# A change to a kernel

A Trainium2 kernel in Tile. Each change is traced through the code before it is run; then its result is given, and at the end why.

## The inputs

From the reference program:

~~~python
D_MODEL = 1024
BATCH = 1
SEQ = 1024
DEPTH = 1
PLE_DIM = 256
D_FF = 2816
SSM_GROUP_CH = 16
SSM_GROUPS = 32
D_SSM = SSM_GROUPS * SSM_GROUP_CH
SSM_STATE = 64
GMLP_HEADS = 8
GMLP_HEAD_DIM = 64
D_GMLP = GMLP_HEADS * GMLP_HEAD_DIM
CHUNK = 128
D_IN = D_SSM + 2 * D_GMLP + 2 * D_MODEL
LN_EPS = 1e-5
DEEPNORM_ALPHA = (2.0 * DEPTH) ** 0.25
DEEPNORM_BETA = (8.0 * DEPTH) ** -0.25
kernel_name = "hybrid_s5_gmlp_macaron_deepnorm"
_first_inputs = setup_inputs
_narrow_inputs = setup_inputs
~~~

The reference program's inputs, by name, type and shape:

~~~text
x: float32 [1, 1024, 1024]
p: float32 [1, 1, 1024, 256]
ffn1_w_in: float32 [1, 1024, 5632]
ffn1_w_out: float32 [1, 2816, 1024]
ln1_g: float32 [1, 1024]
ln1_b: float32 [1, 1024]
mix_w_in: float32 [1, 1024, 3584]
ssm_lambda_re: float32 [1, 32, 64]
ssm_lambda_im: float32 [1, 32, 64]
ssm_log_dt: float32 [1, 32]
ssm_b_re: float32 [1, 32, 64, 16]
ssm_b_im: float32 [1, 32, 64, 16]
ssm_c_re: float32 [1, 32, 16, 64]
ssm_c_im: float32 [1, 32, 16, 64]
ssm_d: float32 [1, 512]
ssm_glu_w: float32 [1, 512, 512]
ssm_glu_b: float32 [1, 512]
gmlp_ln_g: float32 [1, 512]
gmlp_ln_b: float32 [1, 512]
gmlp_w_s: float32 [1, 8, 128, 128]
gmlp_b_s: float32 [1, 8, 128]
up_a: float32 [1, 512, 1024]
up_b: float32 [1, 512, 1024]
mix_w_out: float32 [1, 1024, 1024]
ln2_g: float32 [1, 1024]
ln2_b: float32 [1, 1024]
ffn2_w_in: float32 [1, 1024, 5632]
ffn2_w_out: float32 [1, 2816, 1024]
ln3_g: float32 [1, 1024]
ln3_b: float32 [1, 1024]
ple_w_proj: float32 [1, 256, 1024]
ple_w_gate: float32 [1, 1024, 1024]
~~~

## The kernel

This version passes the check below. Parts that the changes do not touch are left out, as marked.

~~~python
import math
from contextlib import ExitStack
import concourse.bass as bass
import concourse.tile as tile
from concourse import mybir
from concourse.masks import make_identity
from concourse._compat import with_exitstack
F32 = mybir.dt.float32
F32R = mybir.dt.float32r
I32 = mybir.dt.int32
AF = mybir.ActivationFunctionType
ALU = mybir.AluOpType
PSUM = bass.MemoryType.PSUM
DRAM = bass.MemoryType.DRAM
P = 128
T = 1024
D = 1024
NT = T // P
# ... lines 19 to 24 stand in the diff
NS = 64
QS = 8
NCK = T // QS
DS = NG * CH
HEADS = 8
HD = 64
CHUNK = 128
# ... lines 32 to 37 stand in the diff
def hybrid_layer(ctx, tc, t, out):
    nc = tc.nc
    DVE, ACT, POOL, PE = nc.vector, nc.scalar, nc.gpsimd, nc.tensor
# ... lines 41 to 47 stand in the diff
    dram = ctx.enter_context(tc.tile_pool(name="dram", bufs=1, space=DRAM))
    def bank(name):
        return ps.tile([P, 512], F32, name=name, tag="mm")
    def tbank(name):
        return pst.tile([P, 512], F32, name=name, tag="tr")
# ... lines 53 to 58 stand in the diff
        unit_at[key] = len(units)
        units.append((key, pieces))
    def cols(w, c0, n):
        return w[:, c0:c0 + n].rearrange("(k p) c -> p k c", p=P)
    def ffn_units(nm, w_in, w_out):
        def io(f):
            add_unit((nm, "g", f), [(0, 1024, cols(w_in, f * P, P))])
            add_unit((nm, "u", f), [(0, 1024, cols(w_in, FF + f * P, P))])
        def oo(f):
            add_unit((nm, "o", f), [(0, 1024, w_out[f * P:(f + 1) * P, :])])
        for step in ffn_steps():
            if step[0] == "h":
                io(step[1])
            else:
                for f in step[1]:
# ... lines 74 to 80 stand in the diff
            if gi < len(groups) and f > groups[gi][-1]:
                steps.append(("o", groups[gi]))
                gi += 1
        while gi < len(groups):
            steps.append(("o", groups[gi]))
            gi += 1
        return steps
# ... lines 88 to 92 left out
    ffn_units("f1", w1i, w1o)
    for nm, c0 in (("zv", 2 * DS), ("za", 0), ("zu", DS)):
        for q in range(4):
            add_unit((nm, q), [(0, 1024, wm[q * 256:(q + 1) * 256, c0:c0 + 512].rearrange("(k p) c -> p k c", p=P))])
# ... lines 97 to 109 stand in the diff
            m = step[1]
            add_unit(("up", m), [(0, 512, cols(upa, m * P, P)), (512, 512, cols(upb, m * P, P))])
        else:
            for m in step[1]:
                add_unit(("mo", m), [(0, 1024, wmo[m * P:(m + 1) * P, :])])
    ffn_units("f2", w2i, w2o)
    for dh in range(2):
        for q in range(4):
# ... lines 118 to 139 stand in the diff
        hi, lo = made.pop(key)
        v = lambda a: a.rearrange("p (k c) -> p k c", c=inner)
        return v(hi), v(lo)
    ident = const.tile([P, P], F32, name="ident")
    make_identity(nc, ident)
    def load_ln(p, g, b, n, nm):
        gt = p.tile([P, n], F32, name=f"lng_{nm}", tag="lng")
        bt = p.tile([P, n], F32, name=f"lnb_{nm}", tag="lnb")
# ... lines 148 to 153 stand in the diff
        st = small.tile([P, 2, 6], F32, name=f"st_{nm}", tag="st")
        for i in range(nst):
            DVE.bn_stats(out=st[:, i, :], in_=y[:, i * 512:(i + 1) * 512])
# ... lines 157 to 176 stand in the diff
            for i in range(4):
                k = 4 * q + i
                PE.transpose(tb[:, i * P:(i + 1) * P], src[:, k * P:(k + 1) * P], ident)
# ... lines 180 to 191 stand in the diff
        for si, step in enumerate(steps):
            if step[0] == "h":
                f = step[1]
                wg, wu = unit((nm, "g", f), P), unit((nm, "u", f), P)
                gt = gp.tile([P, 2, T], F32R, name=f"g_{nm}_{f}", tag="g")
# ... lines 197 to 202 stand in the diff
                    sg = tmp.tile([P, 512], F32, name=f"sg_{nm}_{f}_{h}", tag="sg")
                    ACT.activation(out=sg, in_=pg, func=AF.Silu)
# ... lines 205 to 210 stand in the diff
                             after if si == len(steps) - 1 else None, f"{nm}_{fs[0]}")
                first = False
    def out_products(pairs, xa, first, after, nm):
        for tt in range(NT):
            ts_ = slice(tt * P, (tt + 1) * P)
            for dh in range(2):
                ds_ = slice(dh * 512, (dh + 1) * 512)
                po = bank(f"po_{nm}_{tt}_{dh}")
                three(po, [((g[:, 0, ts_], g[:, 1, ts_]), (w[0][:, 0, ds_], w[1][:, 0, ds_])) for g, w in pairs])
                if first:
                    DVE.scalar_tensor_tensor(out=xa[:, tt, ds_], in0=xa[:, tt, ds_], scalar=ALPHA, in1=po,
                                             op0=ALU.mult, op1=ALU.add)
                else:
# ... lines 224 to 266 stand in the diff
        wsn = wraw_p.tile([P, 1024], F32, name="wsn", tag="raw").rearrange("p (h s) -> p h s", s=CHUNK)
# ... lines 268 to 349 stand in the diff
    ab_stack = ExitStack()
    ab_p = ab_stack.enter_context(pool("ab", side="right"))
    yah = ab_p.tile([P, 4, T], F32R, name="yah")
    yal = ab_p.tile([P, 4, T], F32R, name="yal")
    ybh = ab_p.tile([P, 4, T], F32R, name="ybh")
    ybl = ab_p.tile([P, 4, T], F32R, name="ybl")
    for h in range(2):
        for j in range(4):
            tb = tbank(f"yb_{h}_{j}")
            for i in range(4):
                PE.transpose(tb[:, i * P:(i + 1) * P], u[:, 4 * h + i, j * P:(j + 1) * P], ident)
            hs = slice(h * 512, (h + 1) * 512)
# ... lines 362 to 372 stand in the diff
        steps = up_steps()
        for si, step in enumerate(steps):
            if step[0] == "h":
                m = step[1]
                w = unit(("up", m), P)
                mt = gp.tile([P, 2, T], F32R, name=f"mix_{m}", tag="g")
                mixed[m] = mt
                for h in range(2):
                    hs = slice(h * 512, (h + 1) * 512)
                    sg = tmp.tile([P, 2, 512], F32, name=f"sgm_{m}_{h}", tag="sg")
                    nc.sync.dma_start(out=sg, in_=sig_d[m, h])
                    pb, pa = bank(f"pub_{m}_{h}"), bank(f"pua_{m}_{h}")
                    three(pb, [((w[0][:, 4 + k, :], w[1][:, 4 + k, :]), (ybh[:, k, hs], ybl[:, k, hs])) for k in range(4)])
                    three(pa, [((w[0][:, k, :], w[1][:, k, :]), (yah[:, k, hs], yal[:, k, hs])) for k in range(4)])
                    DVE.tensor_tensor(out=sg[:, 1, :], in0=sg[:, 1, :], in1=pb, op=ALU.mult)
                    DVE.tensor_tensor(out=sg[:, 0, :], in0=sg[:, 0, :], in1=pa, op=ALU.mult)
                    DVE.tensor_tensor(out=sg[:, 0, :], in0=sg[:, 0, :], in1=sg[:, 1, :], op=ALU.add)
                    split(mt[:, 0, hs], mt[:, 1, hs], sg[:, 0, :])
            else:
                ms = step[1]
                last = si == len(steps) - 1
                if last:
                    ab_stack.close()
                    xt_p = ctx.enter_context(pool("xt2", side="right"))
                    xh = xt_p.tile([P, KD, T], F32R, name="xh2")
# ... lines 398 to 432 stand in the diff
                three(pp, [((pth[:, k, ts_], ptl[:, k, ts_]), (wp[0][:, k, :], wp[1][:, k, :])) for k in range(2)])
                sg = tmp.tile([P, 512], F32, name=f"ple_{dh}_{tt}", tag="sg")
                ACT.activation(out=sg, in_=pg, func=AF.Sigmoid)
# ... lines 436 to 445 stand in the diff
    with pool("sprm") as sp:
        w = sp.tile([P, 40, NP_], F32, name="sprm_w")
        used = [0]
        def new():
            used[0] += 1
            return w[:, used[0] - 1, :]
        def tt(op, a, b, o=None):
            o = new() if o is None else o
            DVE.tensor_tensor(out=o, in0=a, in1=b, op=op)
            return o
        def tsc(a, s1, op0, s2=None, op1=None, o=None):
            o = new() if o is None else o
            if op1 is None:
# ... lines 459 to 462 left out
        def stt(a, s, b, op0, op1, o=None):
            o = new() if o is None else o
            DVE.scalar_tensor_tensor(out=o, in0=a, scalar=s, in1=b, op0=op0, op1=op1)
            return o
        mul = lambda a, b, o=None: tt(ALU.mult, a, b, o)
        add = lambda a, b, o=None: tt(ALU.add, a, b, o)
        sub = lambda a, b, o=None: tt(ALU.subtract, a, b, o)
        lre, lim, ldt = new(), new(), new()
        nc.gpsimd.dma_start(out=lre, in_=t["ssm_lambda_re"][0].rearrange("(t a) p -> (a p) t", a=2),
                            allow_slow_non_contiguous=True)
        nc.gpsimd.dma_start(out=lim, in_=t["ssm_lambda_im"][0].rearrange("(t a) p -> (a p) t", a=2),
                            allow_slow_non_contiguous=True)
        ldt_v = t["ssm_log_dt"][0].rearrange("(t a) -> a t", a=2)
# ... lines 476 to 481 stand in the diff
            keep_ = used[0]
            res = new()
            x = tsc(x, -170.0, ALU.max, 170.0, ALU.min)
            n = rint(tsc(x, 1.4426950408889634, ALU.mult))
            r = stt(n, -0.693359375, x, ALU.mult, ALU.add)
            r = stt(n, 2.12194440e-4, r, ALU.mult, ALU.add, r)
            q = tsc(r, 1.0 / 5040, ALU.mult)
            for c in (1.0 / 720, 1.0 / 120, 1.0 / 24, 1.0 / 6, 0.5, 1.0):
                stt(q, c, r, ALU.add, ALU.mult, q)
            tsc(q, 1.0, ALU.add, o=q)
            n1 = rint(tsc(n, 0.5, ALU.mult))
            n2 = sub(n, n1)
            for m in (n1, n2):
                e = new()
                tsc(m, 127.0, ALU.add, 8388608.0, ALU.mult, e.bitcast(I32))
                mul(q, e, q)
# ... lines 498 to 501 left out
        mag = exp(mul(lre, dt))
        th = mul(lim, dt)
# ... lines 504 to 515 left out
        tsc(c_, 1.0, ALU.add, o=c_)
# ... lines 517 to 529 left out
        pr, pi = pw[:, 0], pw[:, 1]
# ... lines 531 to 537 left out
        while n < QS:
            shp = [P, NP_, n]
            x1, x2 = big[:, 0, :, 0:n], big[:, 1, :, 0:n]
# ... lines 541 to 550 left out
        m8 = keep("mag8", [P, NP_])
# ... lines 552 to 557 left out
        for lev in range(-3, 7):
# ... lines 559 to 562 left out
            else:
                mul(cr, cr, b1)
                mul(ci, ci, b2)
                sub(b1, b2, orr)
                stt(cr, 2.0, ci, ALU.mult, ALU.mult, oi)
            mul(orr, orr, b1)
            mul(oi, oi, b2)
            add(b1, b2, b1)
            tsc(b1, -0.5, ALU.mult, 1.5, ALU.add, b1)
            mul(orr, b1, orr)
            mul(oi, b1, oi)
            cr, ci = orr, oi
        nr = tsc(ar, -1.0, ALU.add)
        den = mul(lre, lre)
        d2 = mul(lim, lim)
        add(den, d2, den)
        DVE.reciprocal(out=den, in_=den)
        q1, q2 = mul(nr, lre), mul(ai, lim)
        add(q1, q2, q1)
        cfr = mul(q1, den, q1)
        q3 = mul(ai, lre, q2)
# ... lines 584 to 592 stand in the diff
        cfi_b = cfi.unsqueeze(2).to_broadcast(shp)
        mul(cfr_b, bl[:, 0], bb[:, 0])
        mul(cfi_b, bl[:, 1], bb[:, 1])
        sub(bb[:, 0], bb[:, 1], bb[:, 0])
        mul(cfr_b, bl[:, 1], bb[:, 1])
# ... lines 598 to 623 stand in the diff
    pw, bb, ct, rot, m8, dm = (par[k] for k in ("pw", "bb", "ct", "rot", "mag8", "dm"))
    wt = sp.tile([P, 2 * SL, 2, P], F32, name="ssm_wt")
    ca = sp.tile([P, 2, SL, 2, QS, CH], F32, name="ssm_ca")
    cbd = sp.tile([P, 2, SL, 2, CH], F32, name="ssm_cbd")
    dmat = sp.tile([P, QS, SG * CH], F32, name="ssm_dmat")
    for z in (wt, ca, cbd, dmat):
        POOL.memset(z, 0.0)
    for sl in range(NG // SG):
        t0 = sl * SL
        tsl = slice(t0, t0 + SL)
        def tmp(nm, n=SL * P):
            return sp.tile([P, n], F32, name=f"ssm_{nm}_{sl}", tag=nm)
        def cmul(eng, or_, oi, ar, ai, br, bi, x1, x2, conj=False):
            eng.tensor_tensor(out=x1, in0=ar, in1=br, op=ALU.mult)
            eng.tensor_tensor(out=x2, in0=ai, in1=bi, op=ALU.mult)
            eng.tensor_tensor(out=or_, in0=x1, in1=x2, op=ALU.add if conj else ALU.subtract)
            eng.tensor_tensor(out=x1, in0=ai, in1=br, op=ALU.mult)
            eng.tensor_tensor(out=x2, in0=ar, in1=bi, op=ALU.mult)
            eng.tensor_tensor(out=oi, in0=x1, in1=x2, op=ALU.subtract if conj else ALU.add)
        shp = [P, SL, QS, CH]
        v4 = lambda a: a.rearrange("p (t s i) -> p t s i", t=SL, i=CH)
        px1, px2 = tmp("px1"), tmp("px2")
# ... lines 646 to 648 left out
        pr, pi = pw[:, 0, tsl, 0:QS], pw[:, 1, tsl, 0:QS]
        cmul(POOL, v4(qm[:, 0, :]), v4(qm[:, 1, :]), bc_s(pr), bc_s(pi), bc_i(bb[:, 0, tsl, :]), bc_i(bb[:, 1, tsl, :]),
             v4(px1), v4(px2))
        tb = tbank(f"ssm_wt_{sl}")
        for ri in range(2):
# ... lines 654 to 657 left out
        for a in range(2):
            hs = slice(a * NS, (a + 1) * NS)
            ACT.copy(out=wt[:, :, a, hs], in_=tv[:, :, hs])
        pr, pi = pw[:, 0, tsl, 1:QS + 1], pw[:, 1, tsl, 1:QS + 1]
        for a in range(2):
            hp = slice(a * NS, (a + 1) * NS)
            ACT.copy(out=cbd[hp, 0, :, a, :], in_=ct[hp, 0, tsl, :])
            ACT.mul(out=cbd[hp, 1, :, a, :], in_=ct[hp, 1, tsl, :], mul=-1.0)
        ctr, cti = bc_i(ct[:, 0, tsl, :]), bc_i(ct[:, 1, tsl, :])
        POOL.tensor_tensor(out=v4(px1), in0=bc_s(pr), in1=ctr, op=ALU.mult)
        POOL.tensor_tensor(out=v4(px2), in0=bc_s(pi), in1=cti, op=ALU.mult)
        for a in range(2):
            hp = slice(a * NS, (a + 1) * NS)
            POOL.tensor_tensor(out=ca[hp, 0, :, a, :, :], in0=v4(px1)[hp], in1=v4(px2)[hp], op=ALU.subtract)
        POOL.tensor_tensor(out=v4(px1), in0=bc_s(pi), in1=ctr, op=ALU.mult)
        POOL.tensor_tensor(out=v4(px2), in0=bc_s(pr), in1=cti, op=ALU.mult)
        POOL.tensor_tensor(out=px1, in0=px1, in1=px2, op=ALU.add)
        for a in range(2):
            hp = slice(a * NS, (a + 1) * NS)
            ACT.mul(out=ca[hp, 1, :, a, :, :], in_=v4(px1)[hp], mul=-1.0)
        kb = tbank(f"ssm_k_{sl}")
        for tl in range(SL):
            o = kb[:, tl * 2 * CH:(tl + 1) * 2 * CH]
            for ri in range(2):
                PE.matmul(o, lhsT=qm[:, ri, tl * P:(tl + 1) * P], rhs=cbd[:, ri, tl].rearrange("p a i -> p (a i)"),
                          start=(ri == 0), stop=(ri == 1))
        kt = tmp("kt", SG * CH)
        ACT.copy(out=kt, in_=kb[:, 0:SG * CH])
# ... lines 686 to 692 stand in the diff
        er, ei = v3(e[:, 0, :]), v3(e[:, 1, :])
        for ri, o in ((0, er), (1, ei)):
            DVE.tensor_copy(out=o[:, :, 0:1], in_=rot[:, ri, 0, tsl].unsqueeze(2))
        n = 1
        for lev in range(7):
            s3 = [P, SL, n]
            rr = rot[:, 0, lev, tsl].unsqueeze(2).to_broadcast(s3)
            rim = rot[:, 1, lev, tsl].unsqueeze(2).to_broadcast(s3)
# ... lines 701 to 739 stand in the diff
        "ffn2_w_in", "ffn2_w_out", "ln3_g", "ln3_b", "ple_w_proj", "ple_w_gate"]
def kernel(**inputs):
    import numpy as _np
    import concourse.bacc as _bacc
    import concourse.tile as _tile
    from concourse import mybir as _mybir
    from concourse.bass_utils import run_bass_kernel_spmd as _run
    nc = _bacc.Bacc("TRN2", target_bir_lowering=False, num_devices=1)
    arrays, aps = {}, {}
    for name in _INS:
        a = _np.ascontiguousarray(inputs[name])
# ... lines 751 to 757 stand in the diff
~~~

## The check

Each version is built for the chip and then run in the instruction-level simulator with its race detector on. The run must end, and the outputs must be finite and agree with the reference within bounds. A version can fail by a data race, a semaphore race, a deadlock, NaN or inf, wrong values, a read of memory that it has not written, or a refusal by the build. The simulator fills memory that was never written with NaN and refuses most reads of bytes that still belong to an earlier tile. Tile gives a tile its slot at its first write; tiles of one tag take their slots in the order in which the code first writes them, while other ready work may be reordered; a deadlock over slots is found when the kernel is built.

## Change 1, to the kernel above

~~~diff
--- before.py
+++ after.py
@@ -19,6 +19,7 @@
 KD = D // P
 FF = 2816
 NF = FF // P
+LGRP = 4
 FGRP = 2
 NG = 32
 CH = 16
@@ -32,6 +33,7 @@
 EPS = 1e-5
 ALPHA = 2.0 ** 0.25
 WBUFS = 5
+RAWBUFS = 2
 AHEAD = 3
 MAGIC = 12582912.0
 @with_exitstack
@@ -41,7 +43,7 @@
     def pool(name, bufs=1, side="left", **kw):
         return tc.tile_pool(name=name, bufs=bufs, side=side, **kw)
     const = ctx.enter_context(pool("const"))
-    wraw_p = ctx.enter_context(pool("wraw", 2))
+    wraw_p = ctx.enter_context(pool("wraw", RAWBUFS))
     wsp_p = ctx.enter_context(pool("wsp", WBUFS))
     ps = ctx.enter_context(tc.tile_pool(name="ps", bufs=6, space=PSUM))
     pst = ctx.enter_context(tc.tile_pool(name="pst", bufs=2, space=PSUM))
@@ -53,6 +55,22 @@
     def split(hi, lo, src):
         ACT.copy(out=hi, in_=src)
         DVE.tensor_sub(out=lo, in0=src, in1=hi.bitcast(F32))
+    pe_us = [0.0]
+    put_off = []
+    def defer(us, key, fn):
+        put_off.append((pe_us[0] + us, key, fn))
+    def run_due(due):
+        i = 0
+        while i < len(put_off):
+            if due(put_off[i]):
+                put_off.pop(i)[2]()
+                i = 0
+            else:
+                i += 1
+    def tick():
+        run_due(lambda e: e[0] <= pe_us[0])
+    def need(*keys):
+        run_due(lambda e: e[1] in keys)
     units, unit_at = [], {}
     made = {}
     def add_unit(key, pieces):
@@ -74,7 +92,7 @@
                     oo(f)
     def ffn_steps():
         steps, done = [], 0
-        groups = [list(range(i, min(i + FGRP, NF))) for i in range(0, NF, FGRP)]
+        groups = [list(range(i, i + FGRP)) for i in range(0, NF - LGRP, FGRP)] + [list(range(NF - LGRP, NF))]
         gi = 0
         for f in range(NF):
             steps.append(("h", f))
@@ -97,13 +115,15 @@
     for m in range(KD):
         for nm, c0 in (("ga", 3 * DS), ("gb", 3 * DS + D)):
             add_unit((nm, m), [(0, 1024, cols(wm, c0 + m * P, P))])
+    for q in range(2):
+        add_unit(("gl", q), [(0, 1024, t["ssm_glu_w"][0][q * 256:(q + 1) * 256, :].rearrange("(k p) c -> p k c", p=P))])
     def up_steps():
         steps = []
         for m in range(KD):
             steps.append(("h", m))
-            if m >= 2 and m % 2 == 0:
+            if m in (2, 4):
                 steps.append(("o", [m - 2, m - 1]))
-        steps.append(("o", [KD - 2, KD - 1]))
+        steps.append(("o", list(range(4, KD))))
         return steps
     for step in up_steps():
         if step[0] == "h":
@@ -118,22 +138,28 @@
             add_unit(("pg", dh, q), [(0, 1024, wpg[q * 256:(q + 1) * 256, dh * 512:(dh + 1) * 512]
                                       .rearrange("(k p) c -> p k c", p=P))])
         add_unit(("pp", dh), [(0, 1024, wpp[:, dh * 512:(dh + 1) * 512].rearrange("(k p) c -> p k c", p=P))])
-    next_unit = [0]
-    def make_units(upto):
-        while next_unit[0] <= min(upto, len(units) - 1):
-            i = next_unit[0]
-            key, pieces = units[i]
+    loaded = []
+    def load_units(upto):
+        while len(loaded) <= min(upto, len(units) - 1):
+            i = len(loaded)
             raw = wraw_p.tile([P, 1024], F32, name=f"wr{i}", tag="raw")
-            for o, n, src in pieces:
+            for o, n, src in units[i][1]:
                 dst = raw[:, o:o + n]
                 if len(src.shape) == 3:
                     dst = dst.rearrange("p (k c) -> p k c", c=src.shape[2])
                 nc.sync.dma_start(out=dst, in_=src)
+            loaded.append(raw)
+    n_split = [0]
+    def make_units(upto):
+        while n_split[0] <= min(upto, len(units) - 1):
+            i = n_split[0]
+            load_units(i)
             hi = wsp_p.tile([P, 1024], F32R, name=f"wh{i}", tag="hi")
             lo = wsp_p.tile([P, 1024], F32R, name=f"wl{i}", tag="lo")
-            split(hi, lo, raw)
-            made[key] = (hi, lo)
-            next_unit[0] += 1
+            split(hi, lo, loaded[i])
+            made[units[i][0]] = (hi, lo)
+            n_split[0] += 1
+            load_units(i + RAWBUFS)
     def unit(key, inner):
         i = unit_at[key]
         make_units(i + AHEAD)
@@ -148,6 +174,7 @@
         nc.gpsimd.dma_start(out=gt, in_=g[0].partition_broadcast(P))
         nc.gpsimd.dma_start(out=bt, in_=b[0].partition_broadcast(P))
         return gt, bt
+    RS = POOL
     small = ctx.enter_context(pool("small", 3))
     def layer_norm(y, n, gb, nm):
         nst = n // 512
@@ -157,20 +184,17 @@
         mv = small.tile([P, 2], F32, name=f"mv_{nm}", tag="mv")
         DVE.bn_aggr(out=mv, in_=st[:, :nst, :].rearrange("p a b -> p (a b)"))
         r = small.tile([P, 4], F32, name=f"rs_{nm}", tag="rs")
-        v, h, yv, tt_ = r[:, 0:1], r[:, 1:2], r[:, 2:3], r[:, 3:4]
-        DVE.tensor_scalar(out=v, in0=mv[:, 1:2], scalar1=EPS, scalar2=None, op0=ALU.add)
-        DVE.tensor_scalar(out=h, in0=v, scalar1=-0.5, scalar2=None, op0=ALU.mult)
-        DVE.tensor_scalar(out=tt_.bitcast(I32), in0=v.bitcast(I32), scalar1=1, scalar2=None,
-                          op0=ALU.logical_shift_right)
-        DVE.tensor_scalar(out=yv.bitcast(I32), in0=tt_.bitcast(I32), scalar1=-1.0, scalar2=float(0x5F3759DF),
-                          op0=ALU.mult, op1=ALU.add)
-        for _ in range(4):
-            DVE.tensor_tensor(out=tt_, in0=yv, in1=yv, op=ALU.mult)
-            DVE.tensor_tensor(out=tt_, in0=tt_, in1=h, op=ALU.mult)
-            DVE.scalar_tensor_tensor(out=yv, in0=tt_, scalar=1.5, in1=yv, op0=ALU.add, op1=ALU.mult)
-        DVE.tensor_scalar(out=y, in0=y, scalar1=mv[:, 0:1], scalar2=yv, op0=ALU.subtract, op1=ALU.mult)
-        DVE.tensor_tensor(out=y, in0=y, in1=gb[0], op=ALU.mult)
-        DVE.tensor_tensor(out=y, in0=y, in1=gb[1], op=ALU.add)
+        h, rv, w = r[:, 0:1], r[:, 1:2], r[:, 2:3]
+        RS.tensor_scalar(out=h, in0=mv[:, 1:2], scalar1=EPS, scalar2=0.5, op0=ALU.add, op1=ALU.mult)
+        RS.tensor_scalar(out=rv.bitcast(I32), in0=h.bitcast(I32), scalar1=-0.5, scalar2=float(0x5F3759DF - (1 << 22) - (1 << 31)),
+                         op0=ALU.mult, op1=ALU.add)
+        for _ in range(3):
+            RS.tensor_tensor(out=w, in0=rv, in1=rv, op=ALU.mult)
+            RS.tensor_scalar(out=w, in0=w, scalar1=h, scalar2=-1.5, op0=ALU.mult, op1=ALU.add)
+            RS.tensor_tensor(out=rv, in0=w, in1=rv, op=ALU.mult)
+        DVE.scalar_tensor_tensor(out=y, in0=y, scalar=mv[:, 0:1], in1=gb[0], op0=ALU.subtract, op1=ALU.mult)
+        ACT.mul(out=y, in_=y, mul=rv)
+        POOL.tensor_tensor(out=y, in0=y, in1=gb[1], op=ALU.add)
     def to_T(src, xh, xl, tt, nm):
         for q in range(2):
             tb = tbank(f"xt_{nm}_{tt}_{q}")
@@ -180,12 +204,14 @@
             split(xh[:, 4 * q:4 * q + 4, tt * P:(tt + 1) * P], xl[:, 4 * q:4 * q + 4, tt * P:(tt + 1) * P],
                   tb.rearrange("p (k c) -> p k c", c=P))
     def three(acc, terms):
+        tick()
         n = len(terms)
+        pe_us[0] += 3 * n * 0.216
         for i, ((ah, al), (bh, bl)) in enumerate(terms):
             PE.matmul(acc, lhsT=ah, rhs=bh, start=(i == 0), stop=False)
             PE.matmul(acc, lhsT=ah, rhs=bl, start=False, stop=False)
             PE.matmul(acc, lhsT=al, rhs=bh, start=False, stop=(i == n - 1))
-    def ffn(nm, xh, xl, xa, gp, tmp, after):
+    def ffn(nm, xh, xl, xa, gp, tmp, after, hooks={}):
         g_t = {}
         first = True
         steps = ffn_steps()
@@ -197,6 +223,7 @@
                 g_t[f] = gt
                 for h in range(2):
                     hs = slice(h * 512, (h + 1) * 512)
+                    need(*[("x", i) for i in range(4 * h, 4 * h + 4)])
                     pg, pu = bank(f"pg_{nm}_{f}_{h}"), bank(f"pu_{nm}_{f}_{h}")
                     for acc, w in ((pg, wg), (pu, wu)):
                         three(acc, [((w[0][:, k, :], w[1][:, k, :]), (xh[:, k, hs], xl[:, k, hs])) for k in range(KD)])
@@ -205,6 +232,8 @@
                     gf = tmp.tile([P, 512], F32, name=f"gf_{nm}_{f}_{h}", tag="gf")
                     DVE.scalar_tensor_tensor(out=gf, in0=sg, scalar=0.5, in1=pu, op0=ALU.mult, op1=ALU.mult)
                     split(gt[:, 0, hs], gt[:, 1, hs], gf)
+                if f in hooks:
+                    hooks[f]()
             else:
                 fs = step[1]
                 out_products([(g_t.pop(f), unit((nm, "o", f), T)) for f in fs], xa, first,
@@ -224,43 +253,61 @@
                     DVE.tensor_tensor(out=xa[:, tt, ds_], in0=xa[:, tt, ds_], in1=po, op=ALU.add)
             if after is not None:
                 after(tt)
+    par = {}
     xt_stack = ExitStack()
     xt_p = xt_stack.enter_context(pool("xt1", side="right"))
     xh = xt_p.tile([P, KD, T], F32R, name="xh")
     xl = xt_p.tile([P, KD, T], F32R, name="xl")
     x1_d = dram.tile([NT, P, D], F32, name="x1_d")
-    with pool("xa1", side="right") as xa_p:
+    xa_stack = ExitStack()
+    if True:
+        xa_p = xa_stack.enter_context(pool("xa1", side="right"))
         xa = xa_p.tile([P, NT, D], F32, name="xa1")
         x_v = t["x"][0].rearrange("(n p) d -> n p d", p=P)
         for tt in range(NT):
             nc.sync.dma_start(out=xa[:, tt, :], in_=x_v[tt])
             if tt == 3:
-                make_units(1)
-        for tt in range(NT):
+                load_units(1)
+        for tt in range(4):
             to_T(xa[:, tt, :], xh, xl, tt, "x0")
-        with pool("g1", 3) as gp, pool("t1", 2) as tmp, pool("ln1") as lnp:
-            gb = load_ln(lnp, t["ln1_g"], t["ln1_b"], D, "1")
-            par = ssm_params(nc, tc, const, pool, t, ident, tbank)
+        make_units(1)
+        for tt in range(4, NT):
+            defer(3.0 + 2.0 * (tt - 4), ("x", tt), lambda tt=tt: to_T(xa[:, tt, :], xh, xl, tt, "x0"))
+        with pool("g1", 4) as gp, pool("t1", 2) as tmp, ExitStack() as late:
+            gb = []
+            prm = ssm_params(nc, const, pool, t, ident, tbank, par)
             def after1(tt):
                 layer_norm(xa[:, tt, :], D, gb, f"1_{tt}")
-                to_T(xa[:, tt, :], xh, xl, tt, "x1")
                 nc.gpsimd.dma_start(out=x1_d[tt], in_=xa[:, tt, :])
-            ffn("f1", xh, xl, xa, gp, tmp, after1)
+                defer(9.0, ("x", tt), lambda: to_T(xa[:, tt, :], xh, xl, tt, "x1"))
+            ffn("f1", xh, xl, xa, gp, tmp, after1,
+                {1: lambda: next(prm), 3: lambda: next(prm),
+                 6: lambda: gb.extend(load_ln(late.enter_context(pool("ln1")), t["ln1_g"], t["ln1_b"], D, "1"))})
     sig_d = dram.tile([KD, 2, P, 2, 512], F32, name="sig_d")
-    glu_w = t["ssm_glu_w"][0]
     slots_stack = ExitStack()
-    z16 = slots_stack.enter_context(pool("z16", 3))
+    z1 = slots_stack.enter_context(pool("z1"))
     def z_block(nm, lhs, evac):
         us = [unit((nm, q), 512) for q in range(4)]
         for tt in range(NT):
+            need(("x", tt))
             pz = bank(f"p{nm}_{tt}")
             three(pz, [((lhs(xh, k, tt), lhs(xl, k, tt)),
                         (us[k // 2][0][:, k % 2, :], us[k // 2][1][:, k % 2, :])) for k in range(KD)])
             evac(tt, pz)
     with ExitStack() as mx:
+        nat = lambda a, k, tt: a[:, k, tt * P:(tt + 1) * P]
+        strided = lambda a, k, s: a[:, k, :].rearrange("p (c s) -> p s c", s=QS)[:, s, :]
+        v = z1.tile([P, NT, 512], F32, name="v", tag="z")
+        def ev_v(tt, pz):
+            ACT.activation(out=v[:, tt, :], in_=pz, func=AF.Gelu_apprx_tanh)
+            layer_norm(v[:, tt, :], 512, gbv, f"v_{tt}")
+        with pool("lnv") as lnp:
+            gbv = load_ln(lnp, t["gmlp_ln_g"], t["gmlp_ln_b"], 512, "v")
+            z_block("zv", nat, ev_v)
+        xa_stack.close()
+        z2 = slots_stack.enter_context(pool("z2"))
         mp = mx.enter_context(pool("mp"))
         sigp = mx.enter_context(pool("sigp", 2))
-        gbv = load_ln(mp, t["gmlp_ln_g"], t["gmlp_ln_b"], 512, "v")
         wst = mp.tile([P, HEADS, CHUNK], F32, name="wst")
         bst = mp.tile([P, HEADS], F32, name="bst")
         nc.gpsimd.dma_start(out=bst, in_=t["gmlp_b_s"][0].rearrange("h t -> t h"), allow_slow_non_contiguous=True)
@@ -268,82 +315,84 @@
         nc.gpsimd.dma_start(out=wsn, in_=t["gmlp_w_s"][0].rearrange("h t s -> t h s"))
         POOL.affine_select(out=wsn, in_=wsn, pattern=[[0, HEADS], [-1, CHUNK]], compare_op=ALU.is_ge, fill=0.0,
                            base=0, channel_multiplier=1)
-        for q in range(2):
+        def ws_T(q):
             tb = tbank(f"ws_{q}")
             for i in range(4):
                 PE.transpose(tb[:, i * P:(i + 1) * P], wsn[:, 4 * q + i, :], ident)
             ACT.copy(out=wst[:, 4 * q:4 * q + 4, :], in_=tb.rearrange("p (h s) -> p h s", s=CHUNK))
-        nat = lambda a, k, tt: a[:, k, tt * P:(tt + 1) * P]
-        strided = lambda a, k, s: a[:, k, :].rearrange("p (c s) -> p s c", s=QS)[:, s, :]
-        v = z16.tile([P, NT, 512], F32, name="v", tag="z")
-        def ev_v(tt, pz):
-            ACT.activation(out=v[:, tt, :], in_=pz, func=AF.Gelu_apprx_tanh)
-            layer_norm(v[:, tt, :], 512, gbv, f"v_{tt}")
-        z_block("zv", nat, ev_v)
-        za = z16.tile([P, NG, QS, CH], F32, name="za", tag="z")
+        for q in range(2):
+            defer(8.0, ("ws", q), lambda q=q: ws_T(q))
+        za = z2.tile([P, NG, QS, CH], F32, name="za", tag="za")
         def ev_a(s, pz):
             ACT.copy(out=za[:, :, QS - 1 - s, :], in_=pz.rearrange("p (g i) -> p g i", i=CH))
         z_block("za", strided, ev_a)
-        xg = z16.tile([P, NG, NCK], F32, name="xg", tag="z")
-        for q in range(NG // 4):
+        xg = z2.tile([P, NG, NCK], F32, name="xg", tag="zb")
+        def xg_T(q):
             tb = tbank(f"xg_{q}")
             for i in range(4):
                 PE.transpose(tb[:, i * P:(i + 1) * P], za[:, 4 * q + i, :, :].rearrange("p s i -> p (s i)"), ident)
             (ACT.copy if q % 2 else DVE.tensor_copy)(out=xg[:, 4 * q:4 * q + 4, :], in_=tb.rearrange("p (g c) -> p g c", c=NCK))
-        u = z16.tile([P, NT, 512], F32, name="u", tag="z")
+        for q in range(NG // 4):
+            defer(3.0, ("xg", q), lambda q=q: xg_T(q))
+        u = z2.tile([P, NT, 512], F32, name="u", tag="za")
         z_block("zu", nat, lambda tt, pz: ACT.activation(out=u[:, tt, :], in_=pz, func=AF.Gelu_apprx_tanh))
+        need(("ws", 0), ("ws", 1))
         for h in range(HEADS):
             pb = bank(f"pb_{h}")
             pbv = pb.rearrange("p (c d) -> p c d", d=HD)
             uh = u[:, :, h * HD:(h + 1) * HD]
             PE.matmul(pbv, lhsT=wst[:, h, :], rhs=v[:, :, h * HD:(h + 1) * HD], start=True, stop=True)
             DVE.scalar_tensor_tensor(out=uh, in0=pbv, scalar=bst[:, h:h + 1], in1=uh, op0=ALU.add, op1=ALU.mult)
-        y = z16.tile([P, QS, DS], F32, name="y", tag="z")
-        def gate(nm, gi, m):
-            w = unit((nm, m), P)
-            for h in range(2):
-                hs = slice(h * 512, (h + 1) * 512)
-                pg = bank(f"p{nm}_{m}_{h}")
-                three(pg, [((w[0][:, k, :], w[1][:, k, :]), (xh[:, k, hs], xl[:, k, hs])) for k in range(KD)])
-                sg = sigp.tile([P, 512], F32, name=f"sg_{nm}_{m}_{h}", tag="sig")
-                ACT.activation(out=sg, in_=pg, func=AF.Sigmoid)
-                nc.scalar.dma_start(out=sig_d[m, h, :, gi, :], in_=sg)
-        with pool("ssm") as sp:
-            slices = ssm_slices(nc, sp, bank, tbank, par, ident, xg, y)
-            for m in range(KD):
-                gate("ga", 0, m)
-                next(slices)
-                if m < 6:
-                    gate("gb", 1, m)
-            for _ in slices:
-                pass
-        ygt = z16.tile([P, 4, T], F32, name="ygt", tag="z")
-        glp = mx.enter_context(pool("glp"))
-        for s in range(QS):
-            ACT.activation(out=y[:, s, :], in_=y[:, s, :], func=AF.Gelu_apprx_tanh)
-        for j in range(4):
-            for q in range(2):
-                tb = tbank(f"yt_{j}_{q}")
-                for i in range(4):
-                    PE.transpose(tb[:, i * P:(i + 1) * P], y[:, 4 * q + i, j * P:(j + 1) * P], ident)
-                dst = ygt[:, j, :].rearrange("p (c s) -> p s c", s=QS)[:, 4 * q:4 * q + 4, :]
-                (ACT.copy if q else DVE.tensor_copy)(out=dst, in_=tb.rearrange("p (s c) -> p s c", c=NCK))
-        gw = glp.tile([P, 4, DS], F32, name="gw")
-        nc.sync.dma_start(out=gw, in_=glu_w.rearrange("(k p) c -> p k c", p=P))
-        gate("gb", 1, 6)
-        gate("gb", 1, 7)
+        y = z1.tile([P, QS, DS], F32, name="y", tag="z")
+        def gate(m, gi, h):
+            nm = ("ga", "gb")[gi]
+            if h == 0:
+                gate_w[0] = unit((nm, m), P)
+            w = gate_w[0]
+            hs = slice(h * 512, (h + 1) * 512)
+            pg = bank(f"p{nm}_{m}_{h}")
+            three(pg, [((w[0][:, k, :], w[1][:, k, :]), (xh[:, k, hs], xl[:, k, hs])) for k in range(KD)])
+            sg = sigp.tile([P, 512], F32, name=f"sg_{nm}_{m}_{h}", tag="sig")
+            ACT.activation(out=sg, in_=pg, func=AF.Sigmoid)
+            nc.scalar.dma_start(out=sig_d[m, h, :, gi, :], in_=sg)
+        gate_w = [None]
+        need(*[("xg", q) for q in range(NG // 4)])
+        ssm_stack = ExitStack()
+        slices = ssm_slices(nc, ssm_stack.enter_context(pool("ssm")), bank, tbank, par, ident, xg, y, defer, need)
+        n_slices = 8
+        yg = {}
+        def y_T(j, q):
+            tb = tbank(f"yt_{j}_{q}")
+            for i in range(4):
+                PE.transpose(tb[:, i * P:(i + 1) * P], y[:, 4 * q + i, j * P:(j + 1) * P], ident)
+            v_ = lambda a: a[:, j, :].rearrange("p (c s) -> p s c", s=QS)[:, 4 * q:4 * q + 4, :]
+            split(v_(yg["h"]), v_(yg["l"]), tb.rearrange("p (s c) -> p s c", c=NCK))
+        for i in range(4 * KD):
+            if i % 3 == 0 and i // 3 <= n_slices:
+                if next(slices, None) is None:
+                    ssm_stack.close()
+                    glp = mx.enter_context(pool("glp"))
+                    for s in range(QS):
+                        ACT.activation(out=y[:, s, :], in_=y[:, s, :], func=AF.Gelu_apprx_tanh)
+                    yg["h"] = z2.tile([P, 4, T], F32R, name="ygh", tag="zb")
+                    yg["l"] = glp.tile([P, 4, T], F32R, name="ygl")
+                    for j in range(8):
+                        defer(9.0 + j, ("y", j), lambda j=j: y_T(j // 2, j % 2))
+            gate(i // 4, (i // 2) % 2, i % 2)
+        need(*[("y", j) for j in range(8)])
+        wgl = [unit(("gl", q), DS) for q in range(2)]
+        ya = z1.tile([P, 4, T], F32, name="ya", tag="z")
         for h in range(2):
             hs = slice(h * 512, (h + 1) * 512)
-            sgs = []
             for j in range(4):
                 pg = bank(f"pglu_{h}_{j}")
-                for k in range(4):
-                    PE.matmul(pg, lhsT=gw[:, k, j * P:(j + 1) * P], rhs=ygt[:, k, hs], start=(k == 0), stop=(k == 3))
-                sg = glp.tile([P, 512], F32, name=f"glu_{h}_{j}", tag=f"glu{j}")
+                js = slice(j * P, (j + 1) * P)
+                three(pg, [((wgl[k // 2][0][:, k % 2, js], wgl[k // 2][1][:, k % 2, js]),
+                            (yg["h"][:, k, hs], yg["l"][:, k, hs])) for k in range(4)])
+                sg = glp.tile([P, 512], F32, name=f"glu_{h}_{j}", tag=f"glu{j % 2}")
                 ACT.activation(out=sg, in_=pg, func=AF.Sigmoid, bias=par["glu_b"][:, j:j + 1])
-                sgs.append(sg)
-            for j in range(4):
-                DVE.tensor_tensor(out=ygt[:, j, hs], in0=ygt[:, j, hs], in1=sgs[j], op=ALU.mult)
+                POOL.tensor_tensor(out=ya[:, j, hs], in0=yg["h"][:, j, hs].bitcast(F32), in1=yg["l"][:, j, hs].bitcast(F32), op=ALU.add)
+                DVE.tensor_tensor(out=ya[:, j, hs], in0=ya[:, j, hs], in1=sg, op=ALU.mult)
     xt_stack.close()
     xa_p = ctx.enter_context(pool("xa2", side="right"))
     xa = xa_p.tile([P, NT, D], F32, name="xa2")
@@ -362,11 +411,11 @@
             split(ybh[:, j, hs], ybl[:, j, hs], tb)
         for j in range(4):
             hs = slice(h * 512, (h + 1) * 512)
-            split(yah[:, j, hs], yal[:, j, hs], ygt[:, j, hs])
+            split(yah[:, j, hs], yal[:, j, hs], ya[:, j, hs])
     slots_stack.close()
     for tt in range(NT):
         nc.gpsimd.dma_start(out=xa[:, tt, :], in_=x1_d[tt])
-    with pool("mx", 3) as gp, pool("t3", 2) as tmp, pool("ln2") as lnp:
+    with pool("mx", 4) as gp, pool("t3", 2) as tmp, pool("ln2") as lnp:
         gb = load_ln(lnp, t["ln2_g"], t["ln2_b"], D, "2")
         mixed = {}
         first = True
@@ -398,35 +447,39 @@
                     xl = xt_p.tile([P, KD, T], F32R, name="xl2")
                 def after2(tt):
                     layer_norm(xa[:, tt, :], D, gb, f"2_{tt}")
-                    to_T(xa[:, tt, :], xh, xl, tt, "x2")
+                    defer(9.0, ("x", tt), lambda: to_T(xa[:, tt, :], xh, xl, tt, "x2"))
                 out_products([(mixed.pop(m), unit(("mo", m), T)) for m in ms], xa, first, after2 if last else None,
                              f"mo_{ms[0]}")
                 first = False
-    with pool("g2", 3) as gp, pool("t2", 2) as tmp, pool("ln3") as lnp:
+    with pool("g2", 4) as gp, pool("t2", 2) as tmp, pool("ln3") as lnp:
         gb = load_ln(lnp, t["ln3_g"], t["ln3_b"], D, "3")
         def after3(tt):
             layer_norm(xa[:, tt, :], D, gb, f"3_{tt}")
-            to_T(xa[:, tt, :], xh, xl, tt, "x3")
+            defer(9.0, ("x", tt), lambda: to_T(xa[:, tt, :], xh, xl, tt, "x3"))
         ffn("f2", xh, xl, xa, gp, tmp, after3)
     with pool("pl") as pp_, pool("plt", 3) as tmp:
         pr = pp_.tile([P, NT, 256], F32, name="pr")
         nc.sync.dma_start(out=pr, in_=t["p"][0, 0].rearrange("(n p) d -> p n d", p=P))
         pth = pp_.tile([P, 2, T], F32R, name="pth")
         ptl = pp_.tile([P, 2, T], F32R, name="ptl")
+        def p_T(k, q):
+            tb = tbank(f"pt_{k}_{q}")
+            for i in range(4):
+                PE.transpose(tb[:, i * P:(i + 1) * P], pr[:, 4 * q + i, k * P:(k + 1) * P], ident)
+            split(pth[:, k, q * 512:(q + 1) * 512], ptl[:, k, q * 512:(q + 1) * 512], tb)
         for k in range(2):
             for q in range(2):
-                tb = tbank(f"pt_{k}_{q}")
-                for i in range(4):
-                    PE.transpose(tb[:, i * P:(i + 1) * P], pr[:, 4 * q + i, k * P:(k + 1) * P], ident)
-                split(pth[:, k, q * 512:(q + 1) * 512], ptl[:, k, q * 512:(q + 1) * 512], tb)
+                defer(4.0, ("p", k, q), lambda k=k, q=q: p_T(k, q))
         for dh in range(2):
             ds_ = slice(dh * 512, (dh + 1) * 512)
             us = [unit(("pg", dh, q), 512) for q in range(4)]
             for tt in range(NT):
                 ts_ = slice(tt * P, (tt + 1) * P)
+                need(("x", tt))
                 pg = bank(f"ppg_{dh}_{tt}")
                 three(pg, [((xh[:, k, ts_], xl[:, k, ts_]),
                             (us[k // 2][0][:, k % 2, :], us[k // 2][1][:, k % 2, :])) for k in range(KD)])
+                need(("p", 0, tt // 4), ("p", 1, tt // 4))
                 if tt == 0:
                     wp = unit(("pp", dh), 512)
                 pp = bank(f"ppp_{dh}_{tt}")
@@ -436,10 +489,9 @@
                 DVE.tensor_tensor(out=sg, in0=sg, in1=pp, op=ALU.mult)
                 DVE.tensor_tensor(out=sg, in0=sg, in1=xa[:, tt, ds_], op=ALU.add)
                 nc.scalar.dma_start(out=out[0, ts_, ds_], in_=sg)
-def ssm_params(nc, tc, const, pool, t, ident, tbank):
+def ssm_params(nc, const, pool, t, ident, tbank, par):
     DVE, ACT, POOL, PE = nc.vector, nc.scalar, nc.gpsimd, nc.tensor
     NP_ = NG // 2
-    par = {}
     def keep(nm, shape):
         par[nm] = const.tile(shape, F32, name=f"par_{nm}")
         return par[nm]
@@ -476,6 +528,20 @@
         for a in range(2):
             nc.gpsimd.dma_start(out=ldt[a * NS:(a + 1) * NS, :], in_=ldt_v[a].partition_broadcast(NS),
                                 allow_slow_non_contiguous=True)
+        bl = sp.tile([P, 2, NP_, CH], F32, name="sprm_b")
+        for i, nm in enumerate(("ssm_b_re", "ssm_b_im")):
+            nc.gpsimd.dma_start(out=bl[:, i], in_=t[nm][0].rearrange("(t a) p i -> (a p) t i", a=2))
+        cl = sp.tile([P, 2, 4, 2, NS], F32, name="sprm_c")
+        for i, nm in enumerate(("ssm_c_re", "ssm_c_im")):
+            for dup in range(2):
+                nc.gpsimd.dma_start(out=cl[:, i, :, dup, :], in_=t[nm][0].rearrange("(q g) i p -> (g i) q p", q=4))
+        dm = keep("dm", [CH, NG, CH])
+        nc.gpsimd.dma_start(out=dm.rearrange("p g i -> p (g i)"), in_=t["ssm_d"][0].partition_broadcast(CH))
+        POOL.affine_select(out=dm, in_=dm, pattern=[[0, NG], [1, CH]], compare_op=ALU.is_equal, fill=0.0, base=0,
+                           channel_multiplier=-1)
+        gb = keep("glu_b", [P, 4])
+        nc.gpsimd.dma_start(out=gb, in_=t["ssm_glu_b"][0].rearrange("(j p) -> p j", p=P), allow_slow_non_contiguous=True)
+        yield
         def rint(a, o=None):
             return tsc(a, MAGIC, ALU.add, -MAGIC, ALU.add, o)
         def exp(x):
@@ -584,9 +650,6 @@
         q4 = mul(nr, lim, d2)
         sub(q3, q4, q3)
         cfi = mul(q3, den, q3)
-        bl = sp.tile([P, 2, NP_, CH], F32, name="sprm_b")
-        for i, nm in enumerate(("ssm_b_re", "ssm_b_im")):
-            nc.gpsimd.dma_start(out=bl[:, i], in_=t[nm][0].rearrange("(t a) p i -> (a p) t i", a=2))
         bb = keep("bb", [P, 2, NP_, CH])
         shp = [P, NP_, CH]
         cfr_b = cfr.unsqueeze(2).to_broadcast(shp)
@@ -598,26 +661,16 @@
         mul(cfi_b, bl[:, 0], bl[:, 0])
         add(bb[:, 1], bl[:, 0], bb[:, 1])
         ct = keep("ct", [P, 2, NP_, CH])
-        for i, nm in enumerate(("ssm_c_re", "ssm_c_im")):
-            cv = t[nm][0].rearrange("g i p -> (g i) p")
+        for i in range(2):
             tb = tbank(f"ct_{i}")
             for q in range(4):
-                cl = sp.tile([P, 2, NS], F32, name=f"sprm_c{i}{q}", tag="cl")
-                for dup in range(2):
-                    nc.gpsimd.dma_start(out=cl[:, dup, :], in_=cv[q * P:(q + 1) * P, :])
-                PE.transpose(tb[:, q * P:(q + 1) * P], cl.rearrange("p a b -> p (a b)"), ident)
+                PE.transpose(tb[:, q * P:(q + 1) * P], cl[:, i, q].rearrange("p a b -> p (a b)"), ident)
             tv = tb.rearrange("p (t a i) -> p t a i", a=2, i=CH)
             for a in range(2):
                 hp = slice(a * NS, (a + 1) * NS)
                 DVE.tensor_copy(out=ct[hp, i], in_=tv[hp, :, a, :])
-        dm = keep("dm", [CH, NG, CH])
-        nc.gpsimd.dma_start(out=dm.rearrange("p g i -> p (g i)"), in_=t["ssm_d"][0].partition_broadcast(CH))
-        POOL.affine_select(out=dm, in_=dm, pattern=[[0, NG], [1, CH]], compare_op=ALU.is_equal, fill=0.0, base=0,
-                           channel_multiplier=-1)
-        gb = keep("glu_b", [P, 4])
-        nc.gpsimd.dma_start(out=gb, in_=t["ssm_glu_b"][0].rearrange("(j p) -> p j", p=P), allow_slow_non_contiguous=True)
-    return par
-def ssm_slices(nc, sp, bank, tbank, par, ident, xg, y):
+    yield
+def ssm_slices(nc, sp, bank, tbank, par, ident, xg, y, defer, need):
     DVE, ACT, POOL, PE = nc.vector, nc.scalar, nc.gpsimd, nc.tensor
     SL = 2
     SG = 2 * SL
@@ -686,7 +739,7 @@
         DVE.tensor_tensor(out=kt[0:CH, :], in0=kt[0:CH, :],
                           in1=dm[:, sl * SG:(sl + 1) * SG, :].rearrange("p g i -> p (g i)"), op=ALU.add)
         for s in range(QS):
-            nc.gpsimd.dma_start(out=dmat[CH * (QS - 1 - s):P, s, :], in_=kt[0:CH * (s + 1), :])
+            nc.sync.dma_start(out=dmat[CH * (QS - 1 - s):P, s, :], in_=kt[0:CH * (s + 1), :])
         e = sp.tile([P, 2, SL * P], F32, name=f"ssm_e_{sl}", tag="e")
         x1, x2 = tmp("x1"), tmp("x2")
         v3 = lambda a: a.rearrange("p (t c) -> p t c", c=P)
@@ -701,39 +754,45 @@
             cmul(DVE, er[:, :, n:2 * n], ei[:, :, n:2 * n], er[:, :, 0:n], ei[:, :, 0:n], rr, rim,
                  v3(x1)[:, :, 0:n], v3(x2)[:, :, 0:n])
             n *= 2
-        pb = bank(f"ssm_b_{sl}")
-        for j in range(2 * SL):
-            tl = j % SL
-            for a in range(2):
-                PE.matmul(pb[:, j * P:(j + 1) * P], lhsT=wt[:, j, a, :], rhs=xg[:, sl * SG + 2 * tl + a, :],
-                          start=(a == 0), stop=(a == 1))
-        bm = sp.tile([P, 2, SL * P], F32, name=f"ssm_bm_{sl}", tag="bm")
-        n = SL * P
-        cmul(DVE, bm[:, 0, :], bm[:, 1, :], pb[:, 0:n], pb[:, n:2 * n], e[:, 0, :], e[:, 1, :], x1, x2, conj=True)
-        gm = sp.tile([P, 2, SL * P], F32, name=f"ssm_gm_{sl}", tag="gm")
-        for ri in range(2):
+        def states(sl=sl, t0=t0, tmp=tmp, e=e, er=er, ei=ei, x1=x1, x2=x2):
+            pb = bank(f"ssm_b_{sl}")
+            for j in range(2 * SL):
+                tl = j % SL
+                for a in range(2):
+                    PE.matmul(pb[:, j * P:(j + 1) * P], lhsT=wt[:, j, a, :], rhs=xg[:, sl * SG + 2 * tl + a, :],
+                              start=(a == 0), stop=(a == 1))
+            bm = sp.tile([P, 2, SL * P], F32, name=f"ssm_bm_{sl}", tag="bm")
+            n = SL * P
+            cmul(DVE, bm[:, 0, :], bm[:, 1, :], pb[:, 0:n], pb[:, n:2 * n], e[:, 0, :], e[:, 1, :], x1, x2, conj=True)
+            gm = sp.tile([P, 2, SL * P], F32, name=f"ssm_gm_{sl}", tag="gm")
+            for ri in range(2):
+                for tl in range(SL):
+                    cs = slice(tl * P, (tl + 1) * P)
+                    DVE.tensor_tensor_scan(out=gm[:, ri, cs], data0=m8[:, t0 + tl:t0 + tl + 1].to_broadcast([P, P]),
+                                           data1=bm[:, ri, cs], initial=0.0, op0=ALU.mult, op1=ALU.add)
+            hm = sp.tile([P, 2, SL, P], F32, name=f"ssm_h_{sl}", tag="bm")
+            DVE.memset(hm[:, :, :, 0:1], 0.0)
+            c1 = slice(0, P - 1)
+            cmul(DVE, hm[:, 0, :, 1:P], hm[:, 1, :, 1:P], v3(gm[:, 0, :])[:, :, c1], v3(gm[:, 1, :])[:, :, c1],
+                 er[:, :, c1], ei[:, :, c1], v3(x1)[:, :, c1], v3(x2)[:, :, c1])
+            defer(6.0, ("ssm", sl), lambda: outputs(hm))
+        def outputs(hm, sl=sl):
+            py = bank(f"ssm_y_{sl}")
             for tl in range(SL):
-                cs = slice(tl * P, (tl + 1) * P)
-                DVE.tensor_tensor_scan(out=gm[:, ri, cs], data0=m8[:, t0 + tl:t0 + tl + 1].to_broadcast([P, P]),
-                                       data1=bm[:, ri, cs], initial=0.0, op0=ALU.mult, op1=ALU.add)
-        hm = sp.tile([P, 2, SL, P], F32, name=f"ssm_h_{sl}", tag="bm")
-        DVE.memset(hm[:, :, :, 0:1], 0.0)
-        c1 = slice(0, P - 1)
-        cmul(DVE, hm[:, 0, :, 1:P], hm[:, 1, :, 1:P], v3(gm[:, 0, :])[:, :, c1], v3(gm[:, 1, :])[:, :, c1],
-             er[:, :, c1], ei[:, :, c1], v3(x1)[:, :, c1], v3(x2)[:, :, c1])
-        py = bank(f"ssm_y_{sl}")
-        for tl in range(SL):
-            o = py[:, tl * 2 * P:(tl + 1) * 2 * P]
-            for ri in range(2):
-                PE.matmul(o, lhsT=hm[:, ri, tl, :], rhs=ca[:, ri, tl].rearrange("p a s i -> p (a s i)"),
-                          start=(ri == 0), stop=False)
-            for a in range(2):
-                gl = 2 * tl + a
-                PE.matmul(o[:, a * P:(a + 1) * P].rearrange("p (s i) -> p s i", i=CH), lhsT=xg[:, sl * SG + gl, :],
-                          rhs=dmat[:, :, gl * CH:(gl + 1) * CH], start=False, stop=(a == 1))
-        ACT.copy(out=y[:, :, sl * SG * CH:(sl + 1) * SG * CH].rearrange("p s (g i) -> p g s i", i=CH),
-                 in_=py.rearrange("p (g s i) -> p g s i", s=QS, i=CH))
+                o = py[:, tl * 2 * P:(tl + 1) * 2 * P]
+                for ri in range(2):
+                    PE.matmul(o, lhsT=hm[:, ri, tl, :], rhs=ca[:, ri, tl].rearrange("p a s i -> p (a s i)"),
+                              start=(ri == 0), stop=False)
+                for a in range(2):
+                    gl = 2 * tl + a
+                    PE.matmul(o[:, a * P:(a + 1) * P].rearrange("p (s i) -> p s i", i=CH), lhsT=xg[:, sl * SG + gl, :],
+                              rhs=dmat[:, :, gl * CH:(gl + 1) * CH], start=False, stop=(a == 1))
+            ACT.copy(out=y[:, :, sl * SG * CH:(sl + 1) * SG * CH].rearrange("p s (g i) -> p g s i", i=CH),
+                     in_=py.rearrange("p (g s i) -> p g s i", s=QS, i=CH))
+        defer(2.0, ("ssm_b", sl), states)
         yield sl
+        need(("ssm_b", sl))
+        need(("ssm", sl))
 _INS = ["x", "p", "ffn1_w_in", "ffn1_w_out", "ln1_g", "ln1_b", "mix_w_in", "ssm_lambda_re", "ssm_lambda_im",
         "ssm_log_dt", "ssm_b_re", "ssm_b_im", "ssm_c_re", "ssm_c_im", "ssm_d", "ssm_glu_w", "ssm_glu_b",
         "gmlp_ln_g", "gmlp_ln_b", "gmlp_w_s", "gmlp_b_s", "up_a", "up_b", "mix_w_out", "ln2_g", "ln2_b",
@@ -751,7 +810,7 @@
         arrays[f"in_{name}_dram"] = a
         aps[name] = nc.dram_tensor(f"in_{name}_dram", a.shape, _mybir.dt.from_np(a.dtype), kind="ExternalInput").ap()
     out = nc.dram_tensor("out_0_dram", (1, T, D), F32, kind="ExternalOutput").ap()
-    with _tile.TileContext(nc) as tc:
+    with _tile.TileContext(nc) as tc, tc.manual_schedule(engines={nc.tensor.engine}):
         hybrid_layer(tc, aps, out)
     r = _run(nc, [arrays], core_ids=[0])
     return r.results[0]["out_0_dram"]
~~~

### Trace

1. The hunks, in order.
- `LGRP=4`, `RAWBUFS=2`: `wraw` keeps 2 slots.
- `defer/tick/need`: callbacks traced later.
- `ffn_steps`, `up_steps`: last group of four; units `gl` added.
- `load_units`: tag `raw` loaded two ahead of the split; `hi`/`lo` keep 5 slots.
- `layer_norm`: rsqrt on Pool in `r`; scaling on DVE, ACT, Pool.
- `three` ticks; `ffn` gains `need` and hooks.
- FFN1: `g1` 4 slots, `ssm_params` a generator filling `par`, `ln1` opened late, `to_T` deferred.
- Mixer: `z16` becomes `z1` (tag `z`) and `z2` (`za`, `zb`), one slot per tag; `ws_T`, `xg_T`, `y_T` deferred; GLU through `three` into `ya`.
- `mx`, `g2` 4 slots; `x2`, `x3`, `p_T` deferred.
- `ssm_params`: loads hoisted, `cl` is `[P,2,4,2,NS]`.
- `ssm_slices`: `dmat` DMAs on sync; `states`, `outputs` deferred.
- PE under `manual_schedule`, taken here as program order.

2. Do four slots hold the groups? NF=22 gives [0,1]…[16,17],[18..21]. The steps run h0,h1,h2,o[0,1],h3,h4,o[2,3], and end h18,o[16,17],h19,h20,h21,o[18..21]. The peak is 4 tiles against `pool("g1", 4)`. The mixer runs h0,h1,h2,o[0,1],h3,h4,o[2,3],h5,h6,h7,o[4..7]: peak 4, every m covered once. The last steps hold 4 weight units of 5 slots.

3. Does `wsn`, tag `raw`, starve? `unit(("zv",3))` splits up to za2 and loads za3 and zu0, filling both slots. The write order is za3, zu0, `wsn`, zu1. Once the zv matmuls end, `hi` holds za0–za2 with two slots free, so za3 and zu0 split. `wsn` takes one raw slot and zu1 the other. One `three` of 8 terms adds 24×0.216=5.18; `ws_T` at +8.0 fires before za tile 2, with `wsn` already loaded. zu1's split waits for za0, released at the end of the za block, which needs nothing from zu. The chain has no cycle.

4. `u` shares the single `za` slot. At zu tile 0 the tick sees +0, below 3.0. The Gelu into `u[:,0,:]` is therefore traced before the `xg_T` reads of `za`. At tile 1 the tick sees +5.18 and emits all eight `xg_T`. PE order: tile 0 matmuls, 32 transposes, tile 1 matmuls. The transposes need `tr` banks (2), freed by DVE and ACT copies into `xg` (tag `zb`, free). The Gelu has no slot until `za` is released; the ACT copies for odd q are ready work of another tag and may go first. ACT is not in `engines={nc.tensor.engine}`. `za` is then released and `u` written.

5. Other one-slot successions. `y` follows `v`, last read by the `pb` matmuls, earlier on PE. `ygh` follows `xg`, last read in `outputs` of slice 7. `ya` follows `y`; `need(*[("y", j)…])` precedes its first write. Each predecessor is finished without its successor.

6. Is every deferred write traced before its read?
- x0 tiles 4–7: `need` at f=0, h=1.
- x1: `need(("x", tt))` in zv, all before `xa_stack.close()`.
- x2: needed at f=0 of f2, before o[0,1] rewrites `xa`; the lambda then sees `xh2`.
- x3: `need(("x", tt))` before `ppg`. The last FFN step does not read `xh`.
- `p`: `need(("p",0,tt//4),("p",1,tt//4))` before `pp`.
- `ws`, `xg`: explicit `need` lines.
A tick fires before the `start=True` matmul, never inside an accumulation group.

7. Generators. Hook f=1 runs the loads and opens `sprm` above `t1`. Hook f=3 runs to the last `yield`, outside the `with`, so `sprm` closes before `ln1` opens at f=6. `gb` is filled long before `after1`. In the slice loop i=0,3,…,24 gives nine `next` calls. The first yields 0, and `0 is None` is false. The ninth runs both `need` lines for slice 7 and returns None. `need(("ssm_b", sl))` then `need(("ssm", sl))` precede the next slice's writes of `wt`, `ca`, `dmat`, `e`, and the rebinding of `outputs`. Gates run ga0,ga0,gb0,gb0,… to gb7, the order in which units were added.

8. The rsqrt. With v=var+EPS, h=v/2, so bits(h)=bits(v)−2^23, and magic−bits(v)/2 = magic−2^22−bits(h)/2. Subtracting 2^31 gives an int32 near −1.08e9 for v≈1, in range, whose bit pattern is the seed with the sign set: rv=−y0. Each trip forms w=h·rv²−1.5, the negated Newton factor, so rv goes −y0, +y1, −y2, +y3. Three trips end positive. The error goes about 3.4e-2, 1.7e-3, 5e-6, then rounding level. The Trainium skill, "GPSIMD Engine Reference", states that the ordinary elementwise path computes in fp32; rounding at 1e9 moves the seed by some 64 ulp, which Newton removes. The tail computes ((y−mean)·g)·rv+b, equal to the old form. The new Pool operands (`mv`, `r`, `xa`, `v`, `gb`, `ygh`, `ygl`, `ya`) are in SBUF; none is PSUM. The same page warns of cross-core reads between Pool instructions; these are per-partition, and Tile places the waits. On a builder rule for int32 views in a Pool `tensor_scalar`, the Trainium skill does not say.

9. Layouts. `(q g) i p -> (g i) q p`, q=4, gives 8×16=128 rows, the old `cv[q*P:(q+1)*P]`; both `dup` halves are written. Unit `gl` q holds rows 256q+128k+p, and `wgl[k//2][..][:, k%2, js]` selects row block k. `y_T(j//2, j%2)` covers 4×2 blocks of `ygh`/`ygl`. `ya=(hi+lo)·sg` covers all j and h before the `yah` split. The `dmat` DMAs are plain fp32 copies, legal on sync.

10. SBUF per partition, limit about 212992 bytes by the Trainium skill, "SBUF — State Buffer". FFN phases: ident 512, `wraw` 8192, `wsp` 40960, right side 98304, g 32768, tmp 8192, ln 8192: 197120. Adding `bb`, `ct`, `dm` 6144, `mag8` and `glu_b` about 100, `small` about 400 gives 203764. With `sprm` in place of ln: 2560+2048+4096=8704, total 204276, leaving 8716. The shapes of `pw`, `rot`, `big` are left out; their printed indices (two halves, 16 pairs, 9, 7 and 4 entries) reach about 2.5 KiB, inside that margin. The mixer phase holds xt1 65536, z 49152, weights 49152, `mp` and `sigp` 8 KiB, `glp` 20480: about 201.7k with constants. The `ab` phase keeps 48 KiB of z as before.

11. Weighing. No step led to a certain fault: slot counts meet their peaks, each deferred producer has a `need`, the rsqrt sign ends positive, and space fits with a few KiB spare. The riskiest new access is the write of `u` into the slot of `za`, traced before the transposes; it is closed by `defer(3.0, ("xg", q), …)` firing at zu tile 1 and by the schedule fixing PE only. What remains possible is a refusal of the Pool int32 seed, of space, or a slot deadlock at build. The version is expected to pass.

Verdict before the run: it passes the check (chance of passing: 64 in 100).

### Result

The version passed the check.

## Why change 1 passed

A near version deadlocked:

~~~text
DeadlockException: Deadlock detected!
Tile ssm_e_1_6295 (needed by I-6298, InstTensorCopy from kernel.py::748) is waiting for a slot of tag 'e' of pool 'ssm' (bufs=1); all of that tag's slots are held by ssm_e_0_6068.
Tile ssm_px2_2_6472 (needed by I-6475, InstTensorTensor from kernel.py::691) is waiting for a slot of tag 'px2' of pool 'ssm' (bufs=1); all of that tag's slots are held by ssm_px2_1_6251.
Tile ssm_px1_2_6471 (needed by I-6474, InstTensorTensor from kernel.py::690) is waiting for a slot of tag 'px1' of pool 'ssm' (bufs=1); all of that tag's slots are held by ssm_px1_1_6250.
[cut]
~~~

From that version to this one:

~~~diff
--- before.py
+++ after.py
@@ -306,5 +306,5 @@
             z_block("zv", nat, ev_v)
         xa_stack.close()
-        z2 = slots_stack.enter_context(pool("z2", 2))
+        z2 = slots_stack.enter_context(pool("z2"))
         mp = mx.enter_context(pool("mp"))
         sigp = mx.enter_context(pool("sigp", 2))
@@ -323,9 +323,9 @@
         for q in range(2):
             defer(8.0, ("ws", q), lambda q=q: ws_T(q))
-        za = z2.tile([P, NG, QS, CH], F32, name="za", tag="z")
+        za = z2.tile([P, NG, QS, CH], F32, name="za", tag="za")
         def ev_a(s, pz):
             ACT.copy(out=za[:, :, QS - 1 - s, :], in_=pz.rearrange("p (g i) -> p g i", i=CH))
         z_block("za", strided, ev_a)
-        xg = z2.tile([P, NG, NCK], F32, name="xg", tag="z")
+        xg = z2.tile([P, NG, NCK], F32, name="xg", tag="zb")
         def xg_T(q):
             tb = tbank(f"xg_{q}")
@@ -335,5 +335,5 @@
         for q in range(NG // 4):
             defer(3.0, ("xg", q), lambda q=q: xg_T(q))
-        u = z2.tile([P, NT, 512], F32, name="u", tag="z")
+        u = z2.tile([P, NT, 512], F32, name="u", tag="za")
         z_block("zu", nat, lambda tt, pz: ACT.activation(out=u[:, tt, :], in_=pz, func=AF.Gelu_apprx_tanh))
         need(("ws", 0), ("ws", 1))
@@ -375,5 +375,5 @@
                     for s in range(QS):
                         ACT.activation(out=y[:, s, :], in_=y[:, s, :], func=AF.Gelu_apprx_tanh)
-                    yg["h"] = z2.tile([P, 4, T], F32R, name="ygh", tag="z")
+                    yg["h"] = z2.tile([P, 4, T], F32R, name="ygh", tag="zb")
                     yg["l"] = glp.tile([P, 4, T], F32R, name="ygl")
                     for j in range(8):
~~~

A slot is given at a tile's first write, and tiles of one tag are first written in code order. This is the rule stated with the check, not a skill page's.

`defer(3.0, ("xg", q), …)` is not due at zu tile 0 (+0) and fires at tile 1 (+5.18). The Gelu into `u[:, 0, :]` is therefore traced before any write of `xg`.

In the near version `pool("z2", 2)` had one tag `z`, so `za` and `u` took both slots and `xg` came third. `u` is read much later. `za` is released only after 32 transposes into 8 `tr` tiles. That tag has 2 banks, freed only by the copies into `xg`, so the cycle closes.

The cut message does not name this pair; it likely shows downstream waiters. `ssm_e_0_6068` is still to be read by `states` of slice 0, behind `pb` matmuls that read `xg`. `ssm_px1_1_6250` and `ssm_px2_1_6251` likely wait on writes to `ca`, which slice 0's `outputs` has not read.

The deciding line here is `xg = z2.tile(…, tag="zb")`: the copies have a free slot, the banks drain, `za` is released, and `u` (`tag="za"`) follows it. In the earlier kernel `z16` had 3 slots and the transposes were traced before `u`. Chip: not run.

The trace in hindsight. The reason given in step 11 is incomplete. Step 4 decided it: it placed the write of `u` before `xg_T` and saw that the copies land in "`xg` (tag `zb`, free)". Step 11 credited the defer and the PE-only schedule; the near version had both and deadlocked, so they do not suffice: the separate tag is needed as well.

Steps 1 and 4 guessed the meaning of `manual_schedule`. Step 10 estimated the left-out shapes of `pw`, `rot`, `big` and did not sum the phase with pool `ssm` open. The pass settles, for build and simulator, the doubts on space, slots and the Pool int32 seed.

To carry over. When a change defers the instructions that first write a tile, list the tiles of its tag in the new first-write order and count slots again. Check that the deferred tile does not wait for a slot whose release needs that tile's own writes, including through PSUM banks.
